# A change to a kernel

A Trainium2 kernel in raw Bass. Each change is traced through the code before it is run; then its result is given, and at the end why.

## The inputs

From the reference program:

~~~python
D_MODEL = 1024
BATCH = 1
SEQ = 256
DEPTH = 2
N_META = 16
BLK = 128
PAD = BLK - N_META
ROPE_THETA = 10000.0
EPS = 1e-6
NEG = -1e30
FOX_HEADS = 8
FOX_DH = 64
MLA_HEADS = 8
MLA_NOPE = 64
MLA_ROPE = 32
MLA_V = 64
MLA_QLORA = 384
MLA_KVLORA = 256
SWA_HEADS = 8
SWA_KV_HEADS = 2
SWA_DH = 64
WINDOW = 128
BRANCH_W = 512
N_BRANCH = 3
SPLIT_SIZES = (
    FOX_HEADS * FOX_DH, FOX_HEADS * FOX_DH, FOX_HEADS * FOX_DH, FOX_HEADS, BRANCH_W,
    MLA_QLORA, MLA_KVLORA, MLA_ROPE, BRANCH_W,
    SWA_HEADS * SWA_DH, SWA_KV_HEADS * SWA_DH, SWA_KV_HEADS * SWA_DH, BRANCH_W,
    N_BRANCH * D_MODEL,
)
N_IN = sum(SPLIT_SIZES)
MIX_W = D_MODEL // 4
N_BRANCH_2 = 4
CHUNK = 64
ROPE_BASE = 10000.0
CONV_K = 4
RET_HEADS = 4
RET_DK = MIX_W // RET_HEADS
RET_DV = MIX_W // RET_HEADS
SSD_HEADS = 4
SSD_P = MIX_W // SSD_HEADS
SSD_N = 128
SSD_GROUPS = 2
SSD_CONV_CH = MIX_W + 2 * SSD_GROUPS * SSD_N
GLA_HEADS = 4
GLA_DK = MIX_W // (2 * GLA_HEADS)
GLA_DV = MIX_W // GLA_HEADS
def setup_inputs(seed=0):
    out = dict(first_inputs(seed))
    for name, value in second_inputs(seed + 1).items():
        if name != "x":
            out[name + "_2"] = value
    return out
def setup_inputs(seed=0):
    import zlib
    import numpy as np
    out = dict(_drawn_inputs(seed))
    spreads = {}
    factors = {'norm_g': 3.106,
     'g_cq': 8.0,
     'g_ckv': 6.299,
     'sinks': 5.607,
     'ret_norm_g_2': 20.437,
     'ssd_conv_b_2': 3.099,
     'ssd_norm_g_2': 11.948,
     'gla_b_alpha_2': 3.5,
     'gla_norm_g_2': 21.0,
     'ml_conv_b_2': 7.532,
     'ml_b_i_2': 64.0,
     'ml_norm_g_2': 22.315,
     'final_norm_g_2': 7.742,
     'ffn_norm_g_2': 6.651}
    for name, (base, spread) in spreads.items():
        noise = np.random.default_rng([zlib.crc32(name.encode()), seed]).standard_normal(out[name].shape)
        drawn = base * np.exp(spread * noise) if base else spread * noise
        out[name] = jnp.asarray(drawn.astype(out[name].dtype))
    for name, factor in factors.items():
        out[name] = (out[name] * factor).astype(out[name].dtype)
    return out
~~~

## The kernel

This version passes the check below. Parts that the changes do not touch are left out, as marked.

~~~python
from contextlib import ExitStack
import numpy as np
import concourse.bass as bass
from concourse import mybir
F32 = mybir.dt.float32
F32R = mybir.dt.float32r
U32 = mybir.dt.uint32
ALU = mybir.AluOpType
ACT = mybir.ActivationFunctionType
AX = mybir.AxisListType
P = 128
D = 1024
KT = D // P
# ... lines 14 to 21 left out
NSLOT = 4
NHIGH = 2
# ... lines 24 to 27 left out
LV = [64, 32, 16, 8, 4, 2, 1]
FF = 2816
EXPERTS = 8
# ... lines 31 to 42 stand in the diff
def up_tile(g, half):
    return 2 * g + half if g < 2 else 4 + 3 * (g - 2) + half
def down_tile(d):
# ... lines 46 to 52 stand in the diff
    def put(name, a):
        full = np.zeros((P, a.shape[1]), f)
        full[:a.shape[0]] = a
        at = sum(x.shape[1] for x in parts)
        cols[name] = (at, a.shape[1])
        parts.append(full)
    def rotation(n, half, lo):
        r = np.zeros((n, n), f)
        for base in range(lo, n, 2 * half):
            for i in range(half):
                r[base + half + i, base + i] = -1.0
                r[base + i, base + half + i] = 1.0
        return r
    def angles(half, n):
        inv = f(THETA) ** (-np.arange(half, dtype=f) / f(half))
# ... lines 68 to 90 left out
    place = np.arange(1, GROUP + 1)
    put("iota", np.tile(np.concatenate([place, place]).astype(f), (P, 1)))
    put("slots", np.tile(np.arange(1, P + 1, dtype=f), (P, 1)))
    put("lead", np.tile(np.arange(8, 0, -1, dtype=f) + 8.0 * P * P * (np.arange(EXPERTS) == 0), (P, 1)))
    put("expert", np.tile(np.arange(EXPERTS, dtype=f), (P, 1)))
    put("room", np.tile(np.array(ROOMS, f), (P, 1)))
# ... lines 97 to 102 left out
    for s in LV:
        levels.append(((i[:, None] // (2 * s) == i[None, :] // (2 * s)) & (i[:, None] // s % 2 == 0)
# ... lines 105 to 107 left out
def build(nc, a, consts, out, events):
    ccols, _, c_shared, c_first = constants()
    with ExitStack() as ctx:
        new = {}
        limit = nc.sbuf_bytes_remaining // 4 - 16
        n_low = (NSLOT + NHIGH) * SLOT + 2 * KT * TA
# ... lines 114 to 118 left out
        at_tail = -(-(at_ring + first_block + sum(n for _, n in ccols.values()) - c_first + 620) // 8) * 8
# ... lines 120 to 133 left out
        mem_high = ctx.enter_context(nc.sbuf_tensor("mem_high", [P, limit - n_low], F32))
# ... lines 135 to 149 left out
        def carve_both(*shape):
            v = carve(*shape)
            lo = top[0] - int(np.prod(shape))
            if lo < n_low:
                return v, shaped(memr[:, lo:top[0]], shape)
            if lo >= at_tail:
                return shaped(mem_tail[:, lo - at_tail:top[0] - at_tail], shape), \
                    shaped(memr_tail[:, lo - at_tail:top[0] - at_tail], shape)
            return v, shaped(memr_ring[:, lo - at_ring:top[0] - at_ring], shape)
        def high_places(*shape):
            _, v = carve_both(*shape)
            return v.bitcast(F32), v
# ... lines 162 to 172 left out
        sq = carve(KT, TA)
# ... lines 174 to 181 left out
        def const(name, parts=P):
            at, n = ccols[name]
            if at < c_shared:
                return cs[0:parts, at:at + n]
            if at < c_first:
                return cs1[0:parts, at - c_shared:at - c_shared + n]
            return cs2[0:parts, at - c_first:at - c_first + n]
# ... lines 189 to 200 left out
        sm = [carve(432) for _ in range(2)]
        ptm = [carve(TA + P) for _ in range(2)]
        ptx = [carve(64) for _ in range(2)]
        assert top[0] <= at_sq + KT * TA
# ... lines 205 to 209 left out
        c_all = sum(n for _, n in ccols.values())
        gates2, gates2_r = carve_both(32, T)
# ... lines 212 to 216 left out
        assert top[0] <= after_z
# ... lines 218 to 221 left out
        assert (mark, upper) == (at_ring, at_tail)
# ... lines 223 to 231 left out
        aw = [carve(W2B) for _ in range(2)] + [late[:, W2B * i:W2B * (i + 1)] for i in range(2)]
        seg = [carve(W2B) for _ in range(2)]
# ... lines 234 to 240 left out
        y2_places = [(*high_places(2, T), high_places(2, T)[1])]
        top[0] = upper + 3 * 2 * 256
        ssd_high = high_places(2, T)
        top[0] = at_conv + 8 * T
        y2_places.append((*ssd_high, high_places(2, T)[1]))
        top[0] = at_xbc
        y2_places += [(*high_places(2, T), high_places(2, T)[1]) for _ in range(2)]
        assert top[0] <= at_conv
        top[0] = at_xbc
        lx = [carve(T) for _ in range(2)]
        lq = [carve(T) for _ in range(2)]
        lk = [carve(T) for _ in range(2)]
        o2 = sq[:, :, 0:T]
        ytok = sq.rearrange("p a b -> p (a b)")[:, 0:2 * D].rearrange("p (t d) -> p t d", t=2)
        x2, h2 = x[:, :, META:TA], h[:, :, 0:T]
        top[0] = mark
        mring, mring_r = map(list, zip(carve_both(6144)))
        act3_h, act3_l = (high_places(3, T) for _ in range(2))
        w2_high = high_places(4, D)
        assert top[0] <= after_z
        top[0] = upper
        for views, v in zip((mring, mring_r), carve_both(6144)):
            views.append(v)
        raw3 = high_places(KT, T)
        raw3_lf, raw3_l = high_places(KT, T)
        raw3 += (raw3_l,)
        top[0] = upper + 6144
        for views, v in zip((mring, mring_r), carve_both(6144)):
            views.append(v)
# ... lines 270 to 273 left out
        raw, raw_r = map(list, zip(*[carve_both(2048) for _ in range(6)]))
        top[0] = mark
        for i in range(5):
            raw.append(mem_ring[:, 2048 * i:2048 * (i + 1)])
            raw_r.append(carve_both(2048)[1])
        htok = [carve(D)]
        assert top[0] <= after_z
        top[0] = -(-(after_z + ccols["decay"][0] - c_first) // 8) * 8
        raw.append(mem_ring[:, top[0] - at_ring:top[0] - at_ring + 2048])
# ... lines 283 to 292 stand in the diff
        act_t, act_h = carve_both(2, 2 * P)
        act_f = act_h.bitcast(F32)
        act_l = high_places(2, 2 * P)[1]
        gt = carve(T)
        route, rank_work = carve(18, 16), carve(8, 64)
        slot_gate = carve(2)
        assert top[0] <= ring_end
        top[0] = at_h + D
        he_l = high_places(KT, P)[1]
        assert top[0] <= at_hh
        top[0] = at_hh
        ye = carve(2, 512)
        htok.append(carve(D))
        assert top[0] <= n_low
        act_e = late[:, 0:4 * P].rearrange("p (a b) -> p a b", a=2)
        pall = [late[:, (4 + 2 * i) * P:(6 + 2 * i) * P].rearrange("p (t c) -> p t c", t=2) for i in range(2)]
        passes = route[:, 17, 0:1].bitcast(mybir.dt.int32)
        by_rank = rank_work[:, 6, 40:48].bitcast(mybir.dt.int32)
        pos_rank, gate_rank = (rank_work[:, 7, i:i + 16].rearrange("p (t e) -> p t e", t=2) for i in (0, 16))
# ... lines 312 to 319 left out
        def family(name):
            if name not in sems:
                sems[name] = ctx.enter_context(nc.semaphore(name))
                counts[name] = 0
            return sems[name]
        def sig(name, *key, by=1):
            s = family(name)
            counts[name] += by
            new[(name, *key)] = counts[name]
            value_of[0] = s, counts[name]
            return s, by
        def at(name, *key):
            return family(name), events.get((name, *key), 1)
        w_loaded = [family(f"w_loaded{i}") for i in range(NSLOT)]
# ... lines 334 to 336 left out
        chunks = []
# ... lines 338 to 358 left out
        class Steps:
            def __init__(self, eng, own):
                self.eng, self.own, self.last = eng, own, None
            def __call__(self, ins, signal=None):
                s, by = signal or sig(self.own)
                ins.then_inc(s, by)
                self.last = value_of[0]
            def settle(self):
                if self.last:
                    self.eng.wait_ge(*self.last)
        pcol, pcol2, param_dmas = {}, {}, []
        def pput(name, n):
            pcol[name] = sum(k for _, k in pcol.values()), n
            assert sum(pcol[name]) <= par.shape[1], pcol[name]
        def pc(name, i=0, parts=P, at_=0):
            c, par_ = (pcol1[name][0] + i, par1) if name in pcol1 else (pcol2[name][0] + i, par2)
            return par_[at_:at_ + parts, c:c + 1]
        def vecs(names, src, n):
# ... lines 377 to 379 left out
            param_dmas.append((par[:, c:c + n * len(names)].rearrange("p (r n) -> p r n", n=n),
# ... lines 381 to 435 left out
        R = [r for l in range(DEPTH) for r in ropes(l)] + [r for l in range(DEPTH) for r in ropes2(l)]
# ... lines 437 to 517 left out
        def mlp(pe, l, total):
            def down(c):
                f0, nf = STEPS[c]
                for F in range(f0, f0 + nf):
                    _, _, low = down_parts(F)
                    high, a_h, a_l = w2_high[1][:, F % 4, :], act3_h[1][:, F % 3, :], act3_l[1][:, F % 3, :]
# ... lines 524 to 531 left out
            for c, (f0, nf) in enumerate(STEPS):
                for f in range(nf):
# ... lines 534 to 549 left out
                    for m, k, i in order:
                        if F == 0 and (m, k, i) == (0, 0, 1):
                            total(TB[1], ("ffn", l), sq[:, 0, :], T)
                        _, _, _, high, low = up_parts(F, m)
                        w_, h_, event = ((high, src[0], "h_high"), (high, src[1], "h_ready"), (low, src[0], None))[i]
# ... lines 555 to 608 left out
        def turns(eng, body):
            n = eng.alloc_register("passes_left")
            eng.reg_mov(n, 1)
            def learn():
                eng.wait_ge(*at("passes_known"))
                eng.reg_mov(n, eng.value_load(passes[0:1, :], min_val=1, max_val=PASSES))
# ... lines 615 to 634 stand in the diff
            return TB[o % 2][:, o // 2 * T:o // 2 * T + T] if t else (*SB, XB, OB)[o][:, 0:T]
        def last_quarter(o):
            return (0, 2, 1, 3)[o]
        def moe_pe(pe, logit, open_group):
# ... lines 639 to 644 left out
            tokens(0)
            logit(KT - 1)
            pe.wait_ge(*at("squares_added", ("ffn", 1), False))
# ... lines 648 to 653 stand in the diff
            bank = open_group(("place",))
            for i, (c, lhsT, rhs, last) in enumerate(((0, tri, sel0, True), (8, const("ones"), sel0, False), (8, tri, sel1, True),
                                                      (16, const("ones"), sel0, False), (16, const("ones"), sel1, True))):
                ins = pe.matmul(bank[:, c:c + 8], lhsT, rhs, start=(i == 0), stop=last, skip_group_check=True)
            ins.then_inc(*sig(f"acc_full{unit['place',] % 2}", "place"))
            pe.wait_ge(*evacuated("place"))
            def gather(p, i):
                n = parts(i) * GROUP
                pe.wait_ge(family("m_pall"), p * EXPERTS + i + 1)
                for j in range(KT):
# ... lines 664 to 666 left out
                    for t in range(2):
                        ins = pe.matmul((XB, OB)[j // 4][:, j % 4 * n:(j % 4 + 1) * n], htok[t][:, j * P:(j + 1) * P],
                                        pall[i % 2][:, t, 0:n], start=(t == 0), stop=(t == 1))
                    if j % 4 == 3:
                        ins.then_inc(family("m_picked"), 1)
            def gates_in(p, i):
                if i == 0:
                    pe.wait_ge(*at("gates_known"))
                for t in range(2):
                    ins = pe.matmul(OB[:, 0:1], pall[i % 2][:, t, :], gate_rank[:, t, TURN[i]:TURN[i] + 1],
                                    start=(t == 0), stop=(t == 1))
                ins.then_inc(family("m_gates"), 1)
            def slot_turn(p, i):
# ... lines 680 to 683 left out
                for t in range(2):
                    ins = pe.transpose(XB[:, t * P:(t + 1) * P], pall[i % 2][:, t, :], const("ident"))
                ins.then_inc(family("m_gt_full"), 1)
            def up(p, g):
                i, c = divmod(g, HALF)
                if g >= 2:
                    pe.wait_ge(family("m_hidden"), p * UPS + g - 1)
                for half in range(2):
                    n = up_tile(g, half)
                    if c == 0:
# ... lines 694 to 700 stand in the diff
                                ins = pe.matmul(ACC[g % 2][:, :], h_[:, kk, :], w_[:, 512 * k:512 * k + 512],
                                                start=(kk == 0 and j == 0), stop=(kk == KT - 1 and j == 2))
                    else:
                        pe.wait_ge(*raw_loaded(p, n))
                        for k in range(4):
# ... lines 706 to 712 stand in the diff
                pe.wait_ge(family("m_hidden"), p * UPS + g + 1)
                for f in range(parts(g // HALF)):
                    ins = pe.transpose(TB[g % 2][:, f * P:(f + 1) * P], act_e[:, g % 2, f * P:(f + 1) * P], const("ident"))
                ins.then_inc(family("m_turned"), 1)
            def down(p, d):
                i, c = divmod(d, HALF)
                n = down_tile(d)
                pe.wait_ge(family("m_act"), p * UPS + d + 1)
                if c == 0 and i:
                    pe.wait_ge(family("m_y"), p * EXPERTS + i)
# ... lines 723 to 729 stand in the diff
                            for j, (a_, w_) in enumerate(((act_h, high), (act_h, low), (act_l, high))):
                                ins = pe.matmul(SB[half][:, :], a_[:, d % 2, f * P:(f + 1) * P], w_[:, at_:at_ + 512],
                                                start=(c == 0 and f == 0 and j == 0),
                                                stop=(c == HALF - 1 and f == 1 and j == 2))
                else:
                    pe.wait_ge(*raw_loaded(p, n))
# ... lines 736 to 742 stand in the diff
            def scatter(p, i, q):
                last = i == EXPERTS - 1
                if q == 0:
                    if not last:
# ... lines 747 to 749 left out
                elif not last:
                    pe.wait_ge(family("m_added"), p * 4 * EXPERTS + 4 * i + 2)
                for j in range(2):
                    for half in range(2):
                        bank, c = spread_bank(i, q, half)[:, j * T:(j + 1) * T], (2 * q + j) * P
                        if heavy(i):
                            ins = pe.matmul(bank, ye[:, half, c:c + P], gt[:, :], start=True, stop=True)
                        else:
                            ins = pe.matmul(bank, ye[64 * half:64 * half + 64, 0, c:c + P], gt[64 * half:64 * half + 64, :],
# ... lines 759 to 769 left out
            def body(p, learn):
                gather(p, 0)
                for g in range(UPS + 2):
                    i, c = divmod(g, HALF)
                    if g == 2 * HALF:
# ... lines 775 to 793 left out
                for q in range(2):
                    scatter(p, EXPERTS - 1, q)
                for o in range(4):
# ... lines 797 to 802 stand in the diff
        def moe_sync(sp):
            def body(p, learn):
                expert = {0: 0}
                for n in range(TILES):
                    g, j = TILE_ORDER[n]
                    i, c = divmod(g, HALF)
                    if i not in expert:
                        r = TURN[i]
# ... lines 811 to 819 stand in the diff
                            .then_inc(family("m_gain_row"), 16)
            turns(sp, body)
        def moe_act(act):
            A, cp = nc.scalar.activation, nc.scalar.copy
            act.wait_ge(*at("token_sums", 0))
            A(token_root, XB[:, 0:2], ACT.Sqrt, bias=eps[:, 0:1], scale=1.0 / D).then_inc(*sig("token_root", 0))
# ... lines 826 to 831 left out
            act.wait_ge(*at("top_diff"))
            A(route[:, 7, 0:2], route[:, 6, 0:2], ACT.Exp).then_inc(*sig("top_exp"))
# ... lines 834 to 842 stand in the diff
                        act.wait_ge(family("m_picked"), p * 2 * EXPERTS + 2 * i + j + 1)
                        cp(he_h[:, 4 * j:4 * j + 4, :], (XB, OB)[j][:, :].rearrange("p (k c) -> p k c", k=4))\
                            .then_inc(family("m_he_high"), 1)
                else:
                    act.wait_ge(family("m_picked"), p * 2 * EXPERTS + 2 * i + 1)
                    cp(he[i % 2][:, 0:4, :], XB[:, 0:4 * GROUP].rearrange("p (k c) -> p k c", k=4)).then_inc(family("m_he"), 1)
            def y_out(p, i):
                act.wait_ge(*tile_done(p, down_tile(HALF * i + HALF - 1)))
                for half in range(parts(i)):
                    ins = cp(ye[:, half, :], SB[half][:, :])
                ins.then_inc(family("m_y"), 1)
            def body(p, learn):
                for s in range(UPS + 2):
# ... lines 856 to 866 stand in the diff
                        A(hid[g % 2][:, 0:n * P].rearrange("p (a b) -> p a b", a=n),
                          ACC[g % 2][:, 0:2 * n * P].rearrange("p (a b) -> p a b", a=n)[:, :, 0:P], ACT.Tanh, scale=0.5)\
# ... lines 869 to 871 left out
                    if c == 9 and i + 1 < EXPERTS:
                        expert_in(p, i + 1)
                    if s >= 2:
                        n = parts((s - 2) // HALF)
                        act.wait_ge(family("m_turned"), p * UPS + s - 1)
                        cp((act_h if n == 2 else act_t)[:, s % 2, 0:n * P], TB[s % 2][:, 0:n * P]).then_inc(family("m_act"), 1)
                        if c == 0 and i:
                            act.wait_ge(family("m_gt_full"), p * EXPERTS + i)
                            cp(gt, XB[:, 0:T]).then_inc(family("m_gt"), 1)
                        if n == 2:
                            high(p, down_tile(s - 2))
# ... lines 883 to 893 left out
        def moe_dve(dve, st):
            V = nc.vector
            S3, TS, TTn = V.scalar_tensor_tensor, V.tensor_scalar, V.tensor_tensor
            def both(i):
                return route[:, i, :].rearrange("p (t e) -> p t e", t=2)
            lt, eq, oh1, oh2, sel, gate, pos = both(0), both(1), both(2), both(3), both(4), both(5), both(8)
# ... lines 900 to 905 left out
            def first_max(best, onehot):
                st.settle()
                st(V.tensor_reduce(best, lt, AX.X, ALU.max))
                st.settle()
                st(TTn(eq, lt, wide(best), ALU.is_equal))
# ... lines 911 to 914 left out
                st(V.tensor_reduce(fm, eq, AX.X, ALU.max))
                st.settle()
                st(TTn(onehot, eq, wide(fm), ALU.is_equal))
                st.settle()
            first_max(m1, oh1)
            st(TS(act_e[:, 0, 0:P], const("segmask")[:, 0:P], 0.0, None, ALU.is_equal))
# ... lines 921 to 925 left out
            st(TTn(dd, m2, m1, ALU.subtract))
            st.settle()
            st(TTn(dd, dd, token_scale, ALU.mult), sig("top_diff"))
            def table(i):
                return rank_work[:, i, :].rearrange("p (a b) -> p a b", a=EXPERTS)
            def down_rows(v):
                return v.unsqueeze(2).broadcast_to((P, EXPERTS, EXPERTS))
            def along(v):
# ... lines 934 to 940 stand in the diff
                for t in range(2):
                    ins = TS(pall[i % 2][:, t, :], const("slots" if heavy(i) else "iota"),
                             pos_rank[:, t, TURN[i]:TURN[i] + 1], None, ALU.is_equal)
                ins.then_inc(family("m_pall"), 1)
            b = full(dve, "place")
            st(TTn(pos, sel, b[:, 0:16].rearrange("p (t e) -> p t e", t=2), ALU.mult))
            st(S3(out=key, in0=b[:, 16:24], scalar=8.0, in1=const("lead"), op0=ALU.mult, op1=ALU.add))
# ... lines 948 to 954 stand in the diff
            st(V.tensor_reduce(rank, table(0), AX.X, ALU.add))
            st.settle()
            st(TTn(table(1), down_rows(const("iota")[:, 0:EXPERTS]), along(rank), ALU.is_equal))
# ... lines 958 to 960 left out
            for t in range(2):
                st(TTn(table(4 + t), table(1), along(pos[:, t, :]), ALU.mult))
            st.settle()
            st(V.tensor_reduce(by_rank_f, table(2), AX.X, ALU.add))
            st(V.tensor_reduce(tot_rank, table(3), AX.X, ALU.add))
            for t in range(2):
                st(V.tensor_reduce(pos_rank[:, t, :], table(4 + t), AX.X, ALU.add))
            dve.wait_ge(*at("top_exp"))
            st(TS(route[:, 12, 0:2], route[:, 7, 0:2], 1.0, None, ALU.add))
            st.settle()
            st(V.tensor_copy(by_rank, by_rank_f))
            st(TTn(over, tot_rank, const("room"), ALU.subtract))
            st(V.reciprocal(route[:, 13, 0:2], route[:, 12, 0:2]))
            st.settle()
            st(TTn(over2, over, const("room"), ALU.subtract))
            st(V.tensor_reduce(most[:, 0:1], over, AX.X, ALU.max))
            st(TTn(route[:, 14, 0:2], route[:, 13, 0:2], route[:, 7, 0:2], ALU.mult))
# ... lines 978 to 1004 stand in the diff
                else:
                    dve.wait_ge(family("m_picked"), p * 2 * EXPERTS + 2 * i + 2)
                    V.tensor_copy(he[i % 2][:, 4:8, :], OB[:, 0:4 * GROUP].rearrange("p (k c) -> p k c", k=4))\
                        .then_inc(family("m_he"), 1)
            def gates_out(p, i):
                dve.wait_ge(family("m_gates"), p * EXPERTS + i + 1)
                TS(slot_gate[:, i % 2:i % 2 + 1], OB[:, 0:1], 0.5, None, ALU.mult).then_inc(family("m_slot_gate"), 1)
            def add(p, i, q):
                dve.wait_ge(family("m_scattered"), p * 2 * EXPERTS + 2 * i + q + 1)
                for half in range(2):
                    v = x2[:, 4 * half + 2 * q:4 * half + 2 * q + 2, :]
                    TTn(v, spread_bank(i, q, half)[:, :].rearrange("p (j c) -> p j c", j=2), v, ALU.add)\
# ... lines 1017 to 1023 left out
                    ALU.mult).then_inc(family("m_out_gained"), 1)
            def body(p, learn):
                for s in range(UPS + 2):
# ... lines 1027 to 1038 stand in the diff
                    if 1 <= s <= UPS:
                        g, n = s - 1, parts((s - 1) // HALF)
                        dve.wait_ge(family("m_tanh"), p * UPS + g + 1)
# ... lines 1042 to 1046 left out
                        S3(out=act_e[:, g % 2, 0:n * P].rearrange("p (a b) -> p a b", a=n),
                           in0=hid[2 + g % 2][:, 0:n * P].rearrange("p (a b) -> p a b", a=n),
                           scalar=slot_gate[:, g // HALF % 2:g // HALF % 2 + 1], in1=pair[:, :, P:2 * P],
                           op0=ALU.mult, op1=ALU.mult).then_inc(family("m_hidden"), 1)
                    if s >= 2 and heavy((s - 2) // HALF):
                        dve.wait_ge(family("m_act"), p * UPS + s - 1)
                        TTn(act_l[:, s % 2, :], TB[s % 2][:, 0:2 * P], act_f[:, s % 2, :], ALU.subtract)\
                            .then_inc(family("m_act_low"), 1)
                        low(p, down_tile(s - 2))
# ... lines 1056 to 1059 left out
                    if c == 6 and i + 1 == EXPERTS:
                        TTn(pos_rank, pos_rank, const("room").unsqueeze(1).broadcast_to((P, 2, EXPERTS)), ALU.subtract)\
# ... lines 1062 to 1065 left out
                    if c == 9 and i + 1 < EXPERTS:
                        expert_in(p, i + 1)
# ... lines 1068 to 1072 left out
                V.tensor_reduce(token_sum, route[:, 16, 0:8].rearrange("p (t r) -> p t r", t=2), AX.X, ALU.add)\
# ... lines 1074 to 1076 left out
        def _(pe):
# ... lines 1078 to 1098 left out
            def chunk(pieces):
                n = len(chunks)
                chunks.append(pieces)
                pe.wait_ge(*at(f"w_loaded{n % NSLOT}", n))
                return n, [wring[n % NSLOT][:, o:o + k * c].rearrange("p (k c) -> p k c", k=k) for o, k, c, _ in pieces]
# ... lines 1104 to 1106 left out
            def split_pieces(src, kt, c, cuts):
                n, first = len(chunks), len(tiles)
                chunks.append([(0, kt, c, src.rearrange("(k p) c -> p k c", p=P))])
                splits.append((n, kt, c, first))
                tiles.extend((len(splits) - 1, c0, c1) for c0, c1 in zip(cuts, cuts[1:]))
                high, low = hring_r[(len(splits) - 1) % NHIGH], wring_r[n % NSLOT]
                return n, first, *(v[:, 0:kt * c].rearrange("p (k c) -> p k c", k=kt) for v in (high, low))
            seen = [-1]
            def gemm3(name, ch, c0, m, operands, out, slots=tuple(range(KT)), key=None, src=(hh, hl), half=None):
                n, first, high, low = ch
# ... lines 1117 to 1120 left out
                bank = ACC[unit[name] % 2] if half else open_group(name)
                kinds = ((high, src[0], "h_high"), (high, src[1], "h_ready"), (low, src[0], None))
                kt = range(len(slots))
# ... lines 1124 to 1141 left out
            def gemm3_two(names, ch, cols, m, lo, n, key, src=(hh, hl), between=None):
                first, high, low = ch[1:]
# ... lines 1144 to 1190 left out
            for l in range(DEPTH):
# ... lines 1192 to 1270 left out
                for t, (t0, nt) in enumerate(KEYS):
                    gemm3(("mv", l, t), ch, 512, 512, lambda w_, h_: (h_[:, t0:t0 + nt], w_), lambda b: b[0:nt, 0:512],
                          slots=(3, 4), src=low_rank[1:])
# ... lines 1274 to 1318 left out
            for l in range(DEPTH):
# ... lines 1320 to 1431 left out
                for j in range(KT):
# ... lines 1433 to 1435 left out
                    if l and not j:
                        pe.sem_inc(family("m_done"), RAW)
# ... lines 1438 to 1447 left out
        def _(sp):
            def ring_chunk(n):
                if n >= NSLOT:
                    sp.wait_ge(*at(*last_use[n - NSLOT]))
                for o, k, c, src in chunks[n]:
                    sp.dma_start(wring[n % NSLOT][:, o:o + k * c].rearrange("p (k c) -> p k c", k=k), src)\
                        .then_inc(*sig(f"w_loaded{n % NSLOT}", n, by=16))
            def mlp_step(c):
                f0, nf = STEPS[c]
                if c >= 3:
                    sp.wait_ge(*at("down_done", sum(STEPS[c - 3]) - 1))
# ... lines 1459 to 1466 left out
            sp.dma_start(cs[:, 0:P], consts[:, 0:P]).then_inc(*sig("tables", by=16))
            sp.dma_start(xs[0:META, 0:D], a["meta_tokens"]).then_inc(*sig("x_loaded", 0, by=16))
# ... lines 1469 to 1473 left out
            for n in range(mid):
                if n == 1:
                    sp.dma_start(cs[:, P:c_shared], consts[:, P:c_shared]).then_inc(*sig("tables_rest", by=16))
                if n == params2_from[0]:
                    sp.wait_ge(*at("o_full", 12 * DEPTH - 1))
                    sp.wait_ge(*at("y_ready", 12 * DEPTH - 1))
# ... lines 1480 to 1486 left out
            sp.wait_ge(*at("mix_done", 0))
            for c in range(12):
                if c == 2:
                    sp.wait_ge(*at("up1", 1))
                    for i in range(2):
                        sp.wait_ge(*at("raw_moved", i))
                mlp_step(c)
            for n in range(mid, len(chunks)):
                if n < mid + 2:
                    sp.wait_ge(*at("up1", NF - 2 + n - mid))
                ring_chunk(n)
            moe_sync(sp)
            for i in range(2):
                sp.wait_ge(*at("act_scaled", i))
                sp.dma_start(out[0, 0:P, 512 * i:512 * i + 512], ytok[:, 0, 512 * i:512 * i + 512])\
                    .then_inc(*sig("out_stored", by=16))
                sp.wait_ge(*at("dve_scaled", i))
                sp.dma_start(out[0, P:2 * P, 512 * i:512 * i + 512], ytok[:, 1, 512 * i:512 * i + 512])\
                    .then_inc(*sig("out_stored", by=16))
            sp.wait_ge(*at("out_stored"))
        @block.gpsimd
        def _(pool):
# ... lines 1509 to 1566 left out
        def _(act):
            A, cp = nc.scalar.activation, nc.scalar.copy
# ... lines 1569 to 1573 left out
            def freed_by(i):
                s_, _, _ = tiles[i]
# ... lines 1576 to 1579 left out
            def high_parts(until, done=None):
                while high_no[0] < until and (done is None or freed_by(high_no[0]) <= done):
# ... lines 1582 to 1585 left out
                    if i == first:
                        act.wait_ge(*at(f"w_loaded{n % NSLOT}", n))
                    if freed_by(i) >= 0:
                        act.wait_ge(*at(*tile_use[freed_by(i)]))
                    raw, high = (v[:, 0:kt * c].rearrange("p (k c) -> p k c", k=kt)[:, :, c0:c1]
                                 for v in (wring[n % NSLOT], hring_r[s_ % NHIGH]))
                    cp(high, raw).then_inc(*sig("w_high", i))
# ... lines 1593 to 1601 left out
            def high_tile(key, k, src, slot, n, lo=0):
                st.settle()
                cp(hh[:, slot, lo:n], src[:, lo:n]).then_inc(*sig("h_high", key, k))
# ... lines 1605 to 1624 left out
            for l in range(DEPTH):
# ... lines 1626 to 1630 left out
                        raw_tile(("raw", l), raw1, "norm_g0", x, k, TA)
# ... lines 1632 to 1645 left out
                def high_some(tiles):
                    for k in tiles:
                        act.wait_ge(*at("h_raw", l, k))
                        cp(hh[:, k, :], h[:, k, :]).then_inc(*sig("h_high", l, k))
# ... lines 1650 to 1799 left out
            for l in range(DEPTH):
# ... lines 1801 to 1804 left out
                def high_some(tiles):
                    for k in tiles:
                        act.wait_ge(*at("h_raw", ("mix", l), k))
                        cp(hh[:, k, 0:T], h[:, k, 0:T]).then_inc(*sig("h_high", ("mix", l), k))
# ... lines 1809 to 1901 left out
                def high_normed(part):
                    for n in NORMED[part]:
                        act.wait_ge(*at("y2_ready", l, n))
                        for k in range(2):
                            st.settle()
                            cp(y2_places[n][1][:, k, :], zs2[:, 2 * n + k, :]).then_inc(*sig("h_high", ("branch2", l, n), k))
# ... lines 1908 to 1922 left out
                def down_high(F):
                    if F >= 4:
                        act.wait_ge(*at("down_done", F - 4))
                    c, raw, _ = down_parts(F)
# ... lines 1927 to 1933 left out
                def up_high(F, m):
# ... lines 1935 to 1939 left out
                    if F < NSLOT:
                        act.wait_ge(*at(*last_use[chunks_before_ffn[0] + F - NSLOT]))
                    c, raw, _, high, _ = up_parts(F, m)
# ... lines 1943 to 2008 left out
        def _(dve):
# ... lines 2010 to 2059 left out
            def low_until(until):
                while low_no[0] < until:
# ... lines 2062 to 2064 left out
                    n, kt, c, _ = splits[s_]
                    dve.wait_ge(*at("w_high", i))
                    raw, high, low = (v[:, 0:kt * c].rearrange("p (k c) -> p k c", k=kt)[:, :, c0:c1]
# ... lines 2068 to 2076 left out
            def low_up(F, m):
                dve.wait_ge(*at("up_high", F, m))
                _, raw, high, _, low = up_parts(F, m)
                st(V.tensor_tensor(low, raw, high, ALU.subtract), sig("up_split", F, m))
            def low_down(F):
                dve.wait_ge(*at("w2_high", F))
                _, raw, low = down_parts(F)
# ... lines 2084 to 2297 left out
            S3, TS, TTn = V.scalar_tensor_tensor, V.tensor_scalar, V.tensor_tensor
# ... lines 2299 to 2361 left out
            for l in range(DEPTH):
# ... lines 2363 to 2543 left out
                def pick(n):
                    dve.wait_ge(*at("level_full", l, n))
                    last = 3 if n < 8 else 1
# ... lines 2547 to 2692 left out
    for _ in range(2):
# ... lines 2694 to 2700 left out
~~~

## The check

Each version is built for the chip and then run in the instruction-level simulator with its race detector on. The run must end, and the outputs must be finite and agree with the reference within bounds. A version can fail by a data race, a semaphore race, a deadlock, NaN or inf, wrong values, a read of memory that it has not written, or a refusal by the build. The simulator fills memory that was never written with NaN and refuses most reads of bytes that still belong to an earlier tile.

## Change 1, to the kernel above

~~~diff
--- before.py
+++ after.py
@@ -31,12 +31,13 @@
 NF = FF // P
 GROUP = 64
 HEAVY = 3
-ROOMS = [2 * GROUP] * HEAVY + [GROUP] * (EXPERTS - HEAVY)
-TURN = [0, 3, 4, 1, 5, 6, 2, 7]
+ROOMS = [2 * GROUP if 0 < r <= HEAVY else GROUP for r in range(EXPERTS)]
+TURN = [0, 4, 1, 5, 2, 6, 3, 7]
 PASSES = max(-(-min(SEQ, 2 * SEQ // max(r, 1)) // n) for r, n in enumerate(ROOMS))
 W2B = 384
 RAW = 12
 HI = 4
+FIRST = RAW + HI
 HALF = NF // 2
 UPS = EXPERTS * HALF
 TILES = 3 * UPS
@@ -46,7 +47,7 @@
     return 3 * d + 6 if d < UPS - 2 else TILES - UPS + d
 TILE_ORDER = {up_tile(g, half): (g, half) for g in range(UPS) for half in range(2)}
 TILE_ORDER.update({down_tile(g): (g, 2) for g in range(UPS)})
-SPLIT = [n for n in range(TILES) if TURN[TILE_ORDER[n][0] // HALF] < HEAVY]
+SPLIT = [n for n in range(TILES) if ROOMS[TURN[TILE_ORDER[n][0] // HALF]] > GROUP]
 def constants():
     f = np.float32
     cols, parts = {}, []
@@ -283,10 +284,13 @@
         raw_r.append(carve_both(2048)[1])
         assert top[0] <= after_z + c_all - c_first
         top[0] = 0
-        assert len(raw) == RAW
-        hi_f, hi_r = map(list, zip(*[high_places(2048) for _ in range(3)]))
+        assert len(raw_r) == RAW
+        raw_hi, hi_r = map(list, zip(*[carve_both(2048) for _ in range(3)]))
+        raw += raw_hi
+        hi_f = [v.bitcast(F32) for v in hi_r]
         hi_f.append(memr_squares[:, 0:2048].bitcast(F32))
         hi_r.append(memr_squares[:, 0:2048])
+        raw.append(sq.rearrange("p a b -> p (a b)")[:, 0:2048])
         assert len(hi_r) == HI
         he_f, he_h = high_places(KT, P)
         he = [carve(KT, GROUP) for _ in range(2)]
@@ -615,20 +619,28 @@
             with eng.Fori(0, n) as p:
                 body(p, learn)
         def tile_done(p, n):
-            return family("m_done"), p * TILES + n + 1 + RAW
+            return family("m_done"), p * (TILES + FIRST) + n + 1 + FIRST
         def gained(k):
             return (asc, tsc)[k // 4][:, k % 4, 0:T]
         token_root, token_scale, token_sum = route[:, 17, 8:10], route[:, 17, 10:12], route[:, 17, 12:14]
         flat_h = h.rearrange("p a b -> p (a b)")
         gain_row, square_out = flat_h[:, 0:D], [flat_h[:, D + i * T:D + (i + 1) * T] for i in range(4)]
         def heavy(i):
-            return TURN[i] < HEAVY
+            return ROOMS[TURN[i]] > GROUP
         def parts(i):
             return 2 if heavy(i) else 1
         def heavy_before(i):
             return sum(heavy(k) for k in range(i))
+        def slot_of(n):
+            return n if n < FIRST else (n - FIRST) % RAW
         def raw_loaded(p, n):
-            return family(f"m_raw{n % RAW}"), p * (16 * TILES // RAW) + 16 * (n // RAW + 1)
+            k = slot_of(n)
+            if k >= RAW:
+                last = max(range(k - RAW, len(chunks), NSLOT))
+                s, before = at(f"w_loaded{k - RAW}", last)
+                return s, p * 16 + before + 16
+            loads = len(range(k, TILES - FIRST, RAW)) + 1
+            return family(f"m_raw{k}"), p * 16 * loads + 16 * (1 if n < FIRST else (n - FIRST) // RAW + 2)
         def split_done(p, n):
             return family("m_split"), p * len(SPLIT) + SPLIT.index(n) + 1
         def out_part(t, o):
@@ -648,6 +660,7 @@
             for t in range(2):
                 ins = pe.matmul(XB[:, t:t + 1], sq[:, 0, t * P:(t + 1) * P], const("ones")[:, 0:1], start=True, stop=True)
             ins.then_inc(*sig("token_sums", 0))
+            pe.sem_inc(family("m_done"), HI)
             tokens(1)
             pe.wait_ge(*at("chosen"))
             sel0, sel1, tri = route[:, 4, 0:8], route[:, 4, 8:16], act_e[:, 0, 0:P]
@@ -694,7 +707,7 @@
                         pe.wait_ge(family("m_he"), p * 2 * EXPERTS + 2 * i + (half + 1 if heavy(i) else 2))
                     if heavy(i):
                         pe.wait_ge(*split_done(p, n))
-                        high, low = hi_r[SPLIT.index(n) % HI], raw_r[n % RAW]
+                        high, low = hi_r[SPLIT.index(n) % HI], raw_r[slot_of(n)]
                         for k in range(4):
                             kk = 4 * half + k
                             for j, (h_, w_) in enumerate(((he_h, high), (he_h, low), (he_l, high))):
@@ -706,7 +719,7 @@
                             kk = 4 * half + k
                             for f in range(2):
                                 ins = pe.matmul(ACC[g % 2][64 * f:64 * f + 64, 0:2 * P], he[i % 2][:, kk, :],
-                                                raw[n % RAW][:, 512 * k + 256 * f:512 * k + 256 * (f + 1)],
+                                                raw[slot_of(n)][:, 512 * k + 256 * f:512 * k + 256 * (f + 1)],
                                                 start=(kk == 0), stop=(kk == KT - 1), skip_group_check=True)
                     ins.then_inc(family("m_done"), 1)
             def turn(p, g):
@@ -723,7 +736,7 @@
                 if heavy(i):
                     pe.wait_ge(*split_done(p, n))
                     pe.wait_ge(family("m_act_low"), p * HEAVY * HALF + heavy_before(i) * HALF + c + 1)
-                    high, low = hi_r[SPLIT.index(n) % HI], raw_r[n % RAW]
+                    high, low = hi_r[SPLIT.index(n) % HI], raw_r[slot_of(n)]
                     for f in range(2):
                         for half in range(2):
                             at_ = f * D + 512 * half
@@ -736,7 +749,7 @@
                     for f in range(2):
                         for half in range(2):
                             ins = pe.matmul(SB[0][64 * half:64 * half + 64, :], act_t[:, d % 2, GROUP * f:GROUP * (f + 1)],
-                                            raw[n % RAW][:, f * D + 512 * half:f * D + 512 * half + 512],
+                                            raw[slot_of(n)][:, f * D + 512 * half:f * D + 512 * half + 512],
                                             start=(c == 0 and f == 0), stop=(c == HALF - 1 and f == 1),
                                             skip_group_check=True)
                 ins.then_inc(family("m_done"), 1)
@@ -797,6 +810,7 @@
                     turn_out(p, o)
                 pe.wait_ge(family("m_out_sums"), p + 1)
                 pe.wait_ge(family("m_out_gained"), p * 4 + 4)
+                pe.sem_inc(family("m_done"), FIRST)
             turns(pe, body)
         def spread_bank(i, q, half):
             return ACC[half] if i == EXPERTS - 1 and q else (XB, OB)[half]
@@ -811,9 +825,12 @@
                         if i == 1:
                             sp.wait_ge(*at("passes_known"))
                         expert[i] = sp.value_load(by_rank[0:1, r:r + 1], min_val=0, max_val=EXPERTS - 1)
-                    sp.wait_ge(family("m_done"), p * TILES + n + 1)
+                    if n < FIRST:
+                        sp.wait_ge(family("m_done"), p * (TILES + FIRST) + n + 1)
+                    else:
+                        sp.wait_ge(*tile_done(p, n - (FIRST if n < FIRST + RAW else RAW)))
                     src = a["moe"][bass.DynSlice(expert[i], 1), c, j].rearrange("o p f -> (o p) f") if i else a["moe"][0, c, j]
-                    sp.dma_start(raw[n % RAW], src).then_inc(family(f"m_raw{n % RAW}"), 16)
+                    sp.dma_start(raw[slot_of(n)], src).then_inc(raw_loaded(p, n)[0], 16)
                     if n == 2 * TILES // EXPERTS:
                         learn()
                         sp.dma_start(gain_row, a["final_norm_g_2"].rearrange("(r d) -> r d", r=1).broadcast_to((P, D)))\
@@ -834,9 +851,8 @@
             def high(p, n):
                 at_ = SPLIT.index(n)
                 act.wait_ge(*raw_loaded(p, n))
-                if at_ >= HI:
-                    act.wait_ge(*tile_done(p, SPLIT[at_ - HI]))
-                cp(hi_r[at_ % HI], raw[n % RAW]).then_inc(family("m_high"), 1)
+                act.wait_ge(*tile_done(p, SPLIT[at_ - HI] if at_ >= HI else FIRST - 1))
+                cp(hi_r[at_ % HI], raw[slot_of(n)]).then_inc(family("m_high"), 1)
             def expert_in(p, i):
                 if heavy(i):
                     for j in range(2):
@@ -856,11 +872,11 @@
                     i, c = divmod(s, HALF)
                     if s == 2 * HALF:
                         learn()
+                    if s == 0:
+                        expert_in(p, 0)
                     if s < UPS and heavy(i):
                         high(p, up_tile(s, 0))
                         high(p, up_tile(s, 1))
-                        if s == 0:
-                            expert_in(p, 0)
                     if 1 <= s <= UPS:
                         g, n = s - 1, parts((s - 1) // HALF)
                         act.wait_ge(*tile_done(p, up_tile(g, 1)))
@@ -934,7 +950,7 @@
                 return v.unsqueeze(1).broadcast_to((P, EXPERTS, EXPERTS))
             key, rank, tot, tot_rank, over, over2, by_rank_f = \
                 (rank_work[:, 6, 8 * i:8 * i + 8] for i in (0, 1, 2, 3, 4, 6, 7))
-            most = rank_work[:, 7, 32:36]
+            most, over3 = rank_work[:, 7, 32:38], rank_work[:, 7, 40:48]
             def place(p, i):
                 if i >= 2:
                     dve.wait_ge(family("m_gt_full"), p * EXPERTS + i - 1)
@@ -948,7 +964,7 @@
             st(V.tensor_copy(tot, b[:, 16:24]), free("place"))
             st.settle()
             for t in range(2):
-                ins = TS(pall[0][:, t, :], const("slots"), pos[:, t, 0:1], None, ALU.is_equal)
+                ins = TS(pall[0][:, t, :], const("iota"), pos[:, t, 0:1], None, ALU.is_equal)
             ins.then_inc(family("m_pall"), 1)
             st(TTn(table(0), along(key), down_rows(key), ALU.is_ge))
             st.settle()
@@ -978,27 +994,31 @@
             st(TTn(gate, oh1, wide(route[:, 13, 0:2]), ALU.mult))
             st.settle()
             st(V.tensor_reduce(most[:, 1:2], over2, AX.X, ALU.max))
+            st(TTn(over3, over2, const("room"), ALU.subtract))
             st(TS(most[:, 2:3], most[:, 0:1], 0.5, 1.0, ALU.is_gt, ALU.add))
             st(TTn(eq, oh2, wide(route[:, 14, 0:2]), ALU.mult))
             st.settle()
             st(TS(most[:, 3:4], most[:, 1:2], 0.5, None, ALU.is_gt))
+            st(V.tensor_reduce(most[:, 4:5], over3, AX.X, ALU.max))
             st(TTn(gate, gate, eq, ALU.add))
             st.settle()
-            st(TTn(passes, most[:, 2:3], most[:, 3:4], ALU.add), sig("passes_known"))
+            st(TTn(most[:, 2:3], most[:, 2:3], most[:, 3:4], ALU.add))
+            st(TS(most[:, 5:6], most[:, 4:5], 0.5, None, ALU.is_gt))
             for t in range(2):
                 st(TTn(table(2 + t), table(1), along(gate[:, t, :]), ALU.mult))
             st.settle()
+            st(TTn(passes, most[:, 2:3], most[:, 5:6], ALU.add), sig("passes_known"))
             for t in range(2):
                 st(V.tensor_reduce(gate_rank[:, t, :], table(2 + t), AX.X, ALU.add), sig("gates_known") if t else None)
             st.settle()
-            assert PASSES == 3
+            assert PASSES == 4
             def low(p, n):
                 at_ = SPLIT.index(n)
                 dve.wait_ge(family("m_high"), p * len(SPLIT) + at_ + 1)
-                TTn(raw_r[n % RAW], raw[n % RAW], hi_f[at_ % HI], ALU.subtract).then_inc(family("m_split"), 1)
-            def expert_in(p, i, halves=(0, 1)):
+                TTn(raw_r[slot_of(n)], raw[slot_of(n)], hi_f[at_ % HI], ALU.subtract).then_inc(family("m_split"), 1)
+            def expert_in(p, i):
                 if heavy(i):
-                    for j in halves:
+                    for j in range(2):
                         dve.wait_ge(family("m_he_high"), p * 2 * HEAVY + 2 * heavy_before(i) + j + 1)
                         TTn(he_l[:, 4 * j:4 * j + 4, :], (XB, OB)[j][:, :].rearrange("p (k c) -> p k c", k=4),
                             he_f[:, 4 * j:4 * j + 4, :], ALU.subtract).then_inc(family("m_he"), 1)
@@ -1027,12 +1047,10 @@
                     i, c = divmod(s, HALF)
                     if s == 2 * HALF:
                         learn()
+                    if s == 0:
+                        expert_in(p, 0)
                     if s < UPS and heavy(i):
-                        if s == 0:
-                            expert_in(p, 0, (0,))
                         low(p, up_tile(s, 0))
-                        if s == 0:
-                            expert_in(p, 0, (1,))
                         low(p, up_tile(s, 1))
                     if c == 1 and s < UPS:
                         gates_out(p, i)
~~~

### Trace

1. Hunks in order.
- `ROOMS` becomes [64,128,128,128,64,64,64,64], `TURN` [0,4,1,5,2,6,3,7]; `PASSES` follows.
- `FIRST = 16`; `SPLIT` and `heavy` key on `ROOMS`.
- `raw` gains indices 12..14 (`raw_hi`, same words as `hi_r[0..2]`) and 15 (`sq[0:2048]`); `raw_r` stays 12.
- `tile_done` uses stride `TILES + FIRST`; new `slot_of`; `raw_loaded` uses `w_loaded0..3` for slots 12..15.
- PE adds `m_done += HI` after `token_sums` and `m_done += FIRST` at each pass end; operands use `slot_of(n)`.
- SP: new waits, new destination and semaphore.
- ACT `high`: new wait. `expert_in(p, 0)` moves on ACT and DVE.
- DVE: `most` widened, `over3`, first `pall[0]` from `iota`, `passes` up to 4.

2. Constants. NF = 22, HALF = 11, UPS = 88, TILES = 264, TILES + FIRST = 280. Heavy turns: TURN[i] in {1,2,3}, so i = 2, 4, 6; len(SPLIT) = 99. PASSES, with SEQ = 256 as in the reference: r=0 gives 256/64 = 4; r=1,2 give 2; r=3 170/128 → 2; r=4 128/64 = 2; r=5..7 give 2. The maximum is 4, matching `assert PASSES == 4`.

3. Tile order. g=0: 0,1; g=1: 2,3; g=2: 4,5; down(0) = 6; g=3: 7,8; down(1) = 9; down(3) = 15; g=6: 16,17. Tiles 0..15 belong to turn 0, now light, so no `raw_r[slot_of(n)]` is indexed at 12 or above. The first heavy tile is up_tile(22,0) = 64, slot (64−16) % 12 = 0.

4. `m_done` count. Before the loop: RAW = 12, then HI = 4, total 16. Tile n of pass p gives p·280 + 16 + n + 1, which is `tile_done`. Pass 0 ends at 280, the `sem_inc` lifts it to 296 = 280 + 16, the base of pass 1. The arithmetic agrees.

5. SP waits for n < 16: value p·280 + n + 1. Pass 0: n = 0..11 wait 1..12, met by the RAW increment; n = 12..15 wait 13..16, met by the HI increment. Pass 1: waits 281..296, met only by the end-of-pass jump 280 → 296. Each value is crossed by one increment, all issued by PE.

6. SP waits for n ≥ 16. n=16, slot 0, waits tile 0; n=27, slot 11, waits tile 11; n=28, slot 0, waits tile 16; n=263, slot 247 % 12 = 7, waits tile 251, slot 235 % 12 = 7. Each load waits on the matmul-attached increment of the slot's previous tile; for split tiles that matmul followed `split_done`, so the ACT and DVE reads are covered.

7. `raw_loaded` for k < 12. `loads` = len(range(k, 248, 12)) + 1: 22 for k = 0..7, 21 for k = 8..11. Slot 0 takes tile 0 and 16, 28, …, 256: 1 + 21 = 22. Tile 16 waits 16·(0+2) = 32, tile 28 waits 48, tile 263 waits 16·22 = 352, the per-pass total of slot 7. Correct.

8. `raw_loaded` for k ≥ 12. `before` is the count recorded at the last ring chunk of that slot, the semaphore's total before MoE; one load per pass gives before + 16(p+1). Could two DMAs share `w_loaded{k}` in flight? PE waits `w_loaded` in `chunk` for every ring chunk before reaching `moe_pe` and the HI increment that releases the new load, so the old one has landed. SP uses only element [0] of the pair.

9. Does the load into `raw[15]` overtake the `token_sums` matmuls? They read `sq[:, 0, t*P:(t+1)*P]`, inside `sq[0:2048]`. SP waits `m_done ≥ 16`, raised by `pe.sem_inc(family("m_done"), HI)`, placed directly after the matmuls with no wait between. The Trainium skill, "PSUM — Partial Sum Buffer", states that a sequencer-only instruction waits only for earlier instructions to be dispatched, so a bare `sem_inc` with no wait or drain between it and the matmul is no completion signal for that matmul. `token_sums` is attached to the matmul, but its printed waiter is ACT; SP does not wait on it. Before n = 15, SP's waits are `m_done` 1..16 only; `passes_known` comes at i = 1, tile 31. So nothing printed orders the DMA write of `sq[0:2048]` after the matmul read of `sq[:, 0, 0:256]`.

10. How does the passing code treat its own bare increments? `pe.sem_inc(family("m_done"), RAW)` stands behind left-out lines 1433 to 1435, so it shows nothing either way. The change's other one follows `pe.wait_ge(family("m_out_sums"), p + 1)` and `m_out_gained`, which are signals from engines downstream of the last matmuls; the HI increment alone has no such wait. In the passing code this region was first written by ACT `high`, far later and on another chain.

11. `raw[12..14]` are words 0..6143 after `top[0] = 0`. Their earlier users are presumably weight-ring slots read by PE matmuls and rewritten in place by DVE; the layout and last readers are in left-out lines. They are released by the same bare increment, here after PE's wait on `squares_added`, which probably lies downstream of them. `logit(KT - 1)` also precedes it; its operands are not printed.

12. ACT `high`, at_ < 4, overwrites `hi_r[0..3]`, which hold tiles 12..15. It waits `tile_done(p, 15)`; the Trainium skill, "TensorE: Matmul & The Clock Gate", states matmuls finish in program order, so 12..14 are done as well. Closed by that wait. At pass end `ytok` sits in `sq[0:2048]`; a pass-1 load of tile 15 waits for 296, behind the `m_out_*` waits, and the output stores come after `moe_sync`.

13. Circular waits? PE needs tiles 12..15 only inside the loop, after the HI increment. `high` for tile 64 waits tile 15, long finished. `expert_in(p, 0)` light: ACT waits `m_picked` 1, DVE 2, each adds one to `m_he`; PE waits 2. Later light counts 2i+2 still match two increments per turn. `m_he_high` uses `heavy_before`: 0, 1, 2 for i = 2, 4, 6. No cycle.

14. DVE routing. `rank_work[:, 7]`: 0..31 ranks, 32..37 `most`, 40..47 `over3`, disjoint; `by_rank` is row 6. `over3` reads `over2` after a settle, its reduce follows another settle, `most[:, 5:6]` and the sum follow a third, `passes` a fourth. `passes` = 1 + three flags, 1..4. The `iota` table repeats 1..64 twice, the form light turns use in `place`, and `lead` pins expert 0 to rank 0, room 64. Values are consistent.

15. Weighing. Counts, slots, asserts and routing close. The fault met first should be step 9: the DMA into `raw[15]` over `sq[:, 0, :]` has no completion edge from the `token_sums` matmuls on any schedule, and it occurs at the start of pass 0. The doubt is whether the detector credits a PE `sem_inc` with earlier matmuls' reads, which the Trainium skill does not say. The forecast is a data race on `sq`.

Verdict before the run: it fails with a data race (chance of passing: 42 in 100).

### Result

The version failed with a data race.

~~~text
RaceCondition: Single-core race (core 0)
WRITE(mem_high) without proper synchronization with prior op READ(mem_high) which is PE instruction #10791, but this WRITE is only synchronized with PE instructions through #10778. The current op is SDMA packets on HWDGE queue of SP (qSPDynamicHW) engines 0,1,2,3,4,5,6,7,8,9,10,11,12,13,14,15 (#261 on engine 0).
Prior Instruction I-12502 :  PE Matmult wait:S[squares_added]>=7 out=[dt.float32@bank6_set:[[512, 128], [1, 1]]] in=[dt.float32@mem_high_set+5028:[[36367, 128], [1, 1]], dt.float32@mem_high_set+2176:[[36367, 128], [1, 128]]] start_tensor_calc=True stop_tensor_calc=True tile_size=(128, 128) tile_position=(0, 0) 
Current Instruction I-16955 :  SP DMACopy wait:S[m_done]>=R[SP_tmp_16952] out=[dt.float32@mem_high_set+2176:[[36367, 128], [1, 2048]]] in=[dt.float32@in_moe_set+2883584:[[2048, 128], [1, 2048]]] queue=qSPDynamicHW mode=Copy oob_is_err=True cce_op=AluOpType.bypass single_packet=False ant_dge_precooked=True  update:S[w_loaded3]+=16
~~~

## Trying a fix

Step 9 found it: the message's WRITE is tile 15's load into `raw[15]`, updating `w_loaded3` after `m_done`; the READ is PE #10791, the second `token_sums` matmul on `sq`, beyond #10778. A repair can put matmul completion before the bare HI increment.

~~~diff
--- before.py
+++ after.py
@@ -661,4 +661,5 @@
                 ins = pe.matmul(XB[:, t:t + 1], sq[:, 0, t * P:(t + 1) * P], const("ones")[:, 0:1], start=True, stop=True)
             ins.then_inc(*sig("token_sums", 0))
+            pe.wait_ge(*at("token_sums", 0))
             pe.sem_inc(family("m_done"), HI)
             tokens(1)
~~~

PE now waits for its own matmul-attached `token_sums` before it adds HI, so `m_done` 13 to 16 implies that both reads of `sq` have completed. No count changes, and the awaited increment needs nothing later from PE, so no cycle arises. The remaining risk is a left-out reader or writer of `sq`, or a fault later in a pass, that this first error hid; the printed counts otherwise close, which favours passing. Chance of passing: 85 in 100.

The patched version passed the check.

The pass confirms that a PE wait on `token_sums` ahead of the HI increment closes the reported edge; the patched version was not run on a chip. The patch cures the fault. `tokens(1)` and the releases of slots 12 to 14 now wait for those matmuls too. A wait in SP before tile 15's load is another place. The try's "second `token_sums` matmul" is false: offset 2176 and `squares_added` mark the first, `t` = 0.

## Why change 1 failed

The deciding rule comes from the Trainium skill, "PSUM — Partial Sum Buffer": a sequencer instruction such as `sem_inc` waits only for earlier instructions to be dispatched, so with no wait or drain between, its increment is no completion signal for them. Before the change the same matmuls stood there, but no DMA loaded an expert tile into `sq`; ACT's `high` wrote there, behind ACT's own wait on `token_sums`. By the skill's rule a chip has the same unordered overwrite; whether the DMA would ever land first is not run.

The trace in hindsight. The forecast was right, by the real cause. Step 9 decided it and holds: a bare `m_done` increment released the load into `raw[15]` over `sq[:, 0, :]`. One sentence of step 8 is false: `split_pieces` also appends to `chunks` and has no printed PE wait on `w_loaded`; for those chunks ACT makes that wait in `high_parts`. The step's conclusion stands.

The result settles the doubt of step 15: the detector does not credit a PE `sem_inc` with the reads of earlier matmuls that no wait or drain before it covers. Steps 10 and 11 rested on left-out lines, and step 11's "probably lies downstream" was a guess; the patched version holds back the release of `raw[12..14]` as well. The pass of the patched version agrees with the counts of steps 4 to 8 and with the absence of a cycle in step 13.

To carry over. When a change releases a write into bytes that earlier engine instructions read, and the release is a standalone `sem_inc`, check that a completion signal covers those reads. The `sem_inc` may stand behind a wait that implies they finished, the release may be attached to the last reading instruction itself, or the engine that issues the write may wait for such a signal itself.
